# A change to a kernel

A Trainium2 kernel in raw Bass. Each change is traced through the code before it is run; then its result is given, and at the end why.

## The inputs

From the reference program:

~~~python
D_MODEL = 1024
BATCH = 1
SEQ = 128
DEPTH = 2
DEC_BATCH = 1
DEC_SEQ = 512
PAST_LEN = 128
GRID_W = 64
BLOCK = 128
A_HEADS = 8
A_KV_HEADS = 2
A_HEAD_DIM = 64
WINDOW = 128
B_HEADS = 4
B_DK = 128
B_DV = 128
CHUNK = 64
SHORT_CONV = 3
C_HEADS = 8
C_Q_LORA = 384
C_KV_LORA = 256
C_NOPE = 128
C_ROPE = 64
C_V = 128
D_FF = 2816
FFN_CONV = 3
ROPE_BASE = 10000.0
EPS = 1e-6
N_MOD = 6
A_Q = A_HEADS * A_HEAD_DIM
A_KV = A_KV_HEADS * A_HEAD_DIM
B_QK = B_HEADS * B_DK
B_VW = B_HEADS * B_DV
B_CONV_CH = 2 * B_QK + B_VW
EVEN_IN = A_Q + 2 * A_KV + B_CONV_CH + B_VW + 4 * B_HEADS
EVEN_OUT = A_Q + B_VW
ODD_IN = C_Q_LORA + C_KV_LORA + C_ROPE
kernel_name = "hybrid_diffusion_prefix_trunk_step"
~~~

The reference program's inputs, by name, type and shape:

~~~text
x_prompt: float32 [1, 128, 1024]
x_sample: float32 [1, 512, 1024]
cache_attn_k: float32 [1, 1, 128, 2, 64]
cache_attn_v: float32 [1, 1, 128, 2, 64]
state_delta_fwd: float32 [1, 1, 4, 128, 128]
state_delta_bwd: float32 [1, 1, 4, 128, 128]
cache_mla_ckv: float32 [1, 1, 128, 256]
cache_mla_kpe: float32 [1, 1, 128, 64]
c: float32 [1, 1024]
c_ctx: float32 [1024]
w_mod: float32 [2, 1024, 6144]
b_mod: float32 [2, 6144]
norm_pre: float32 [2, 2, 1024]
norm_post: float32 [2, 2, 1024]
ffn_w_up: float32 [2, 1024, 5632]
ffn_conv: float32 [2, 3, 5632]
ffn_w_down: float32 [2, 2816, 1024]
ev_w_in: float32 [1, 1024, 2832]
ev_conv: float32 [1, 3, 1536]
ev_a_log: float32 [1, 2, 4]
ev_dt_bias: float32 [1, 2, 4]
ev_sink: float32 [1, 8]
ev_out_norm: float32 [1, 128]
ev_w_out: float32 [1, 1024, 1024]
od_w_in: float32 [1, 1024, 704]
od_q_norm: float32 [1, 384]
od_kv_norm: float32 [1, 256]
od_w_q_up: float32 [1, 384, 1536]
od_w_kv_up: float32 [1, 256, 2048]
od_w_out: float32 [1, 1024, 1024]
~~~

## The kernel

This version passes the check below. Parts that the changes do not touch are left out, as marked.

~~~python
from contextlib import ExitStack
import numpy as np
import concourse.bass as bass
from concourse import mybir
ALU = mybir.AluOpType
ACT = mybir.ActivationFunctionType
AX_X = mybir.AxisListType.X
F32 = mybir.dt.float32
F32R = mybir.dt.float32r
P = 128
D = 1024
KD = D // P
PROMPT, SAMPLE, PAST = 128, 512, 128
P0, S0 = 1, 130
TW = 644
HW = TW // 2
CONDS = ((0, P0, P0 + PROMPT), (1, S0, S0 + SAMPLE))
# ... lines 18 to 20 left out
A_HEADS, A_HD = 8, 64
A_Q, A_KV = 512, 128
B_HEADS = 4
C_HEADS, C_Q, C_KV, C_NOPE, C_ROPE, C_V = 8, 384, 256, 128, 64, 128
D_FF = 2816
FCH = D_FF // P
FH = FCH // 2
EPS = 1e-6
BIG = 1e30
LEVELS = 7
KMAX = FH
V_C, V_PRE, V_POST, V_ECONV, V_QN, V_KVN, V_ON = 0, 16, 48, 80, 116, 119, 121
# ... lines 33 to 37 left out
def shape_constants():
    i = np.arange(P)
    row, col = i[:, None], i[None, :]
# ... lines 41 to 74 left out
def build(nc, a, outs):
    BL = block_table()
    N0_EVEN_IN, N0_EVEN_OUT, N0_FFN0 = 0, 23, 31
    N0_ODD_IN = N0_FFN0 + 2 * (2 * FH + KD)
    N0_ODD_H = N0_ODD_IN + 6
    N0_ODD_OUT = N0_ODD_H + 28
# ... lines 81 to 85 left out
    def S(name):
        if name not in sems:
            sems[name] = stack.enter_context(nc.semaphore(name))
        return sems[name]
    NORMS = (("pre00", KD, 1), ("l2", 8, 8), ("on", 4, 4), ("post00", KD, 1), ("pre01", KD, 1), ("post01", KD, 1),
             ("pre10", KD, 1), ("cq", C_Q // P, 1), ("ckv", C_KV // P, 1), ("post10", KD, 1), ("pre11", KD, 1),
             ("post11", KD, 1))
    CHUNKS = {name: k for name, k, _ in NORMS}
# ... lines 94 to 108 stand in the diff
    at = [0]
    def al(n):
        return -(-n // 8) * 8
    def region(n):
# ... lines 113 to 117 left out
    R_X = region(KD * TW)
    R_H = region(2 * KD * TW)
    R_G = region(2 * al(FH * TW))
    R_F = region(KD * TW)
    R_RAW = region(2 * KMAX * P)
    R_W = region(4 * KMAX * P)
# ... lines 124 to 126 left out
    R_MOD = region(2 * 96 + 4 * 16 + 4 * 16)
# ... lines 128 to 131 left out
    X = place("x_t", [KD, TW], R_X)
    Hh = place("h_hi", [KD, TW], R_H, F32R)
    Hl = place("h_lo", [KD, TW], R_H + KD * TW, F32R)
    Gh = place("g_hi", [FH, TW], R_G, F32R)
    Gl = place("g_lo", [FH, TW], R_G + al(FH * TW), F32R)
    F = place("f_t", [KD, TW], R_F)
    RAW = [place(f"w_raw{s}", [KMAX, P], R_RAW + s * KMAX * P) for s in range(2)]
    WH = [place(f"w_hi{s}", [KMAX, P], R_W + s * KMAX * P, F32R) for s in range(2)]
    WL = [place(f"w_lo{s}", [KMAX, P], R_W + (2 + s) * KMAX * P, F32R) for s in range(2)]
    CT = place("consts", [N_CONST, P], R_CONST)
    VC = place("vec_cols", [512], R_VC)
    MOD = [place(f"mod{l}", [96], R_MOD + 96 * l) for l in range(2)]
    PA = [[place(f"pre_gain{l}{i}", [16], R_MOD + 192 + 16 * (2 * l + i)) for i in range(2)] for l in range(2)]
    PG = [[place(f"post_gain{l}{i}", [16], R_MOD + 256 + 16 * (2 * l + i)) for i in range(2)] for l in range(2)]
    EPSC = place("eps", [8], R_EPS)
    def tslot(name, i, shape=None):
        return place(name, shape or [TW], R_T + i * al(TW))
# ... lines 149 to 155 stand in the diff
    GP = tslot("gated", 5)
    MWS = [place("w_shift", [KD, D], R_H), place("w_scale", [KD, D], R_G + NT * D)]
    XR = [place(f"x_rows{t}", [D], R_G + D * t) for t in range(NT)]
    MROW0 = place("mod_first_rows", [2 * D], R_T + 1024)
# ... lines 160 to 208 left out
    ASM = place("attn_small", [256], R_T + 3072)
# ... lines 210 to 239 left out
    CSM = place("c_small", [256], R_T + 2560)
    ROT = place("rotated", [512], R_T + 2816)
    PS = stack.enter_context(nc.psum_tensor("ps", [P, 8 * 512], F32))
    def bank(b, n=512, p=P):
        return PS[0:p, b * 512:b * 512 + n]
# ... lines 245 to 250 left out
    IDENT, ONES = const(C_ID), const(C_ONES)
    w_hi, w_lo, proj_done = S("w_hi_written"), S("w_lo_written"), S("proj_done")
    evac_a, evac_v = S("evacuated_a"), S("evacuated_v")
    def before(n, by_vector):
        return sum((name in ("even_out", "down", "odd_out")) == by_vector for name, _ in BL[:n])
    def evacuated(n):
        by_vector = before(n + 1, True) > before(n, True)
        return (evac_v if by_vector else evac_a), before(n + 1, by_vector)
# ... lines 259 to 293 left out
    def row(m, j):
        return m[:, j, :] if isinstance(j, int) else m[:, bass.ds(j, 1), :].rearrange("p o c -> p (o c)")
# ... lines 296 to 303 left out
    def att_copy_a(act, u):
        t, h = ALLU[u]
        c0, c1 = att_local(t)
# ... lines 307 to 316 left out
    with stack:
        block = stack.enter_context(nc.Block())
        @block.sync
        def _(sp):
# ... lines 321 to 323 left out
            def load(n, src, slot=None, k=None):
                slot = n % 2 if slot is None else slot
# ... lines 326 to 385 left out
            for l, first, count, done in ((0, 2 * D, 8, 0), (1, 0, 12, 16)):
# ... lines 387 to 391 left out
                with sp.Fori(1, count) as i:
                    for s in range(2):
                        sp.wait_ge(S("mod_rows_done"), 2 * i + (4 + done + s - 1))
# ... lines 395 to 398 left out
            def ffn_loads(l):
                for half in range(2):
                    n0, j0 = N0_FFN[l] + half * (2 * FH + KD), half * FH
                    with sp.Fori(0, FH) as j:
                        for b in range(2):
                            load(n0 + b + 2 * j, up_v[l][:, :, bass.ds(j * P + (b * D_FF + j0 * P), P)],
                                 slot=(n0 + b) % 2, k=KD)
                    n1 = n0 + 2 * FH
                    with sp.Fori(0, KD // 2) as i:
                        for b in range(2):
                            load(n1 + b + 2 * i, down_v[l][:, j0:j0 + FH, bass.ds(i * 2 * P + b * P, P)],
                                 slot=(n1 + b) % 2, k=FH)
# ... lines 411 to 417 stand in the diff
            for c in range(2, 5):
                load(N0_ODD_IN + c, oin_v[:, :, c * P:(c + 1) * P])
            load_two(N0_ODD_IN + 5, [oin_v[:, :, 640:704]] * 2)
            for h in range(C_HEADS):
                nr, nq, nk, nv = odd_blocks(h)
                c0 = h * (C_NOPE + C_ROPE)
                if h % 2 == 0:
                    c1 = c0 + C_NOPE
# ... lines 426 to 429 left out
                if h == 0:
                    sp.wait_ge(S("c_out_rows"), 2)
                    sp.dma_start(new_ckv[0, 0].rearrange("t (k c) -> t k c", c=P), CROW[:, :, :]).then_inc(S("out_written"), 16)
                    sp.dma_start(new_kpe[0, 0], KROW[:, 0:64]).then_inc(S("out_written"), 16)
# ... lines 434 to 436 left out
            for t in range(NT):
                sp.wait_ge(S("y_rows_a"), t + 1)
                sp.wait_ge(S("y_rows_v"), t + 1)
                dst = y_prompt[0] if t == 0 else y_sample[0, (t - 1) * P:t * P, :]
                sp.dma_start(dst, XR[t][:, :]).then_inc(S("out_written"), 16)
            sp.wait_ge(S("out_written"), 16 * (2 + 2 + 2 + NT))
        @block.gpsimd
        def _(pool):
            def lo(n, slot=None, k=None):
                slot = n % 2 if slot is None else slot
                k = BL[n][1] if k is None else k
                pool.wait_ge(w_hi, n + 1)
                pool.tensor_tensor(WL[slot][:, 0:k, :], RAW[slot][:, 0:k, :], WH[slot][:, 0:k, :].bitcast(F32),
                                   ALU.subtract).then_inc(w_lo, 1)
            def zero_gaps(sem, *matrices):
                for x in matrices:
                    pool.memset(x[:, :, 0:1], 0.0)
                    pool.memset(x[:, :, P0 + PROMPT:S0], 0.0)
# ... lines 455 to 465 stand in the diff
                    pool.wait_ge(S("x_turned"), 2 * NT)
                    pool.memset(QKV[:, :, 0:1], 0.0)
                    pool.memset(QKV[:, :, TW - 1:TW], 0.0).then_inc(S("qkv_edges"), 1)
# ... lines 469 to 510 left out
            for n in range(N0_EVEN_OUT, N0_EVEN_OUT + 8):
                lo(n + 2)
            def ffn(l):
                pool.wait_ge(proj_done, N0_FFN[l])
                zero_gaps(S(f"gap_zeroed{l}"), *H2)
                for x in (Gh, Gl):
                    x = x[:, :, :].bitcast(F32)
# ... lines 518 to 523 stand in the diff
                    def body(j, ks):
                        for b in range(2):
                            lo(n0 + 2 + b + 2 * j, slot=(n0 + b) % 2, k=ks)
                        pool.wait_ge(S("g_hi_written"), c0 + 1 + j)
                        pool.tensor_tensor(row(Gl, j)[:, 1:643], GP[:, 1:643], row(Gh, j)[:, 1:643].bitcast(F32),
                                           ALU.subtract).then_inc(S("g_lo_written"), 1)
                    with pool.Fori(0, FH - 1) as j:
                        body(j, KD)
                    body(FH - 1, FH)
                    n1 = n0 + 2 * FH
                    with pool.Fori(0, KD // 2 - 1) as i:
                        for b in range(2):
                            lo(n1 + 2 + b + 2 * i, slot=(n1 + b) % 2, k=FH)
                    for n in (n1 + KD, n1 + KD + 1):
# ... lines 538 to 546 stand in the diff
                slot = n % 2 if slot is None else slot
                k = BL[n][1] if k is None else k
                act.wait_ge(w_landed[slot], landed_by(n) if landed is None else landed)
                if not isinstance(n, int) or n >= 2:
                    act.wait_ge(proj_done, n - 1)
                act.activation(WH[slot][:, 0:k, :], RAW[slot][:, 0:k, :], ACT.Copy).then_inc(w_hi, 1)
            def squares(tag, src, ready, count):
                for k in range(count):
                    ready(k)
                    if k >= 2:
                        act.wait_ge(*of("sum", tag, k - 1))
# ... lines 558 to 579 stand in the diff
            for t in range(NT):
                act.wait_ge(S("x_turned"), 2 * t + 1)
                act.activation(X[:, 0:4, TILES[t]:TILES[t] + P], bank(6).rearrange("p (k c) -> p k c", c=P),
                               ACT.Copy).then_inc(S("x_evac_a"), 1)
            act.wait_ge(S("mod_ready"), 1)
# ... lines 585 to 593 stand in the diff
                b = 2 * (n % 2)
                c = n - 6
                if n < 6:
                    act.activation(halves(QA[:, n, :]), pair(b), ACT.Copy).then_inc(evac_a, 1)
                elif n < 18:
# ... lines 599 to 601 left out
                    act.activation(halves(U[c % 2][:, :]), pair(b), ACT.Copy).then_inc(S("e_u"), 1)
                    act.activation(halves(Y[c % 2][:, :]), pair(b), ACT.Copy,
                                   scale=VC[:, V_ECONV + 12 + c:V_ECONV + 13 + c]).then_inc(evac_a, 1)
# ... lines 605 to 609 left out
                elif n == 22:
                    act.activation(halves(AB[0:16, :]), pair(b, p=16), ACT.Copy).then_inc(evac_a, 1)
# ... lines 612 to 691 left out
            for t in range(NT):
                act.wait_ge(S("va_turned"), t + 1)
                act.activation(AV[:, t, :], bank(6 + t % 2, P), ACT.Copy).then_inc(S("v_rows"), 1)
            def att_out(i, sem):
                t = ATT[i]
                act.wait_ge(S("oa_turned"), i + 1)
                act.activation(Hh[:, 0:4, TILES[t]:TILES[t] + P], q4(bank(6)), ACT.Copy).then_inc(S(sem), 1)
            for u, (t, h) in enumerate(ALLU):
                s = u % 2
                c0, c1 = att_local(t)
# ... lines 702 to 704 left out
                act.activation(PR[s][:, c0:c1], SM[s][:, c0:c1], ACT.Exp, bias=ASM[:, 64 + u:65 + u],
                               scale=A_HD ** -0.5, accum_out=ASM[:, 128 + u:129 + u]).then_inc(S("a_exp"), 1)
                act.activation(ASM[:, 192 + u:193 + u], SNK[:, h:h + 1], ACT.Exp, bias=ASM[:, 64 + u:65 + u]
                               ).then_inc(S("a_sink"), 1)
                if u >= 1:
                    att_copy_a(act, u - 1)
                if h == 3 and t != ATT[0]:
# ... lines 712 to 724 stand in the diff
                    c0 = FH * (2 * l + half)
                    v0 = V_FCONV + (3 * l + 1) * 2 * FCH + half * FH
                    def body(j, ks):
                        c = c0 + j
                        for b in range(2):
                            n = n0 + b + 2 * j
                            slot = (n0 + b) % 2
                            act.wait_ge(proj_done, n + 1)
# ... lines 733 to 737 left out
                            act.activation(halves(U[b][:, :]), pair(2 * slot), ACT.Copy).then_inc(S("f_u"), 1)
# ... lines 739 to 742 left out
                        act.wait_ge(S("f_gated"), c + 1)
                        act.activation(row(Gh, j)[:, 1:643], GP[:, 1:643], ACT.Copy).then_inc(S("g_hi_written"), 1)
                    body(0, KD)
                    with act.Fori(1, FH - 1) as j:
# ... lines 747 to 766 stand in the diff
            for m in range(6):
                n = N0_ODD_IN + m
                act.wait_ge(proj_done, n + 1)
                hi(n + 2)
                dst = CQ[:, m, :] if m < 3 else CKV[:, m - 3, PAST:KW] if m < 5 else KPT[:, PAST:KW]
                act.activation(halves(dst), pair(2 * (n % 2)), ACT.Copy).then_inc(evac_a, 1)
                if m == 2:
                    squares("cq", lambda k: CQ[:, k, :], lambda k: act.wait_ge(*evacuated(N0_ODD_IN + k)), 3)
                    rstd("cq", C_Q)
                    for k in range(3):
                        act.wait_ge(S("cq_scaled"), k + 1)
                        act.activation(CQh[:, k, :], CQ[:, k, :], ACT.Copy).then_inc(S("cq_hi"), 1)
            act.wait_ge(*evacuated(N0_ODD_IN + 4))
            act.wait_ge(*of("stat", "cq", 1))
            squares("ckv", lambda k: CKV[:, k, PAST:KW], lambda k: act.wait_ge(S("cq_scaled"), 3), 2)
            rstd("ckv", C_KV)
            for k in range(2):
                act.wait_ge(S("ckv_scaled"), k + 1)
                act.activation(CKh[:, k, :], CKV[:, k, :], ACT.Copy).then_inc(S("ckv_hi"), 1)
# ... lines 786 to 798 left out
            def odd_turned_copy(u):
# ... lines 800 to 804 left out
                if t != 0:
                    act.activation(CPT[s][:, 512:640], PS[:, CTP + 512:CTP + 640], ACT.Copy).then_inc(S("c_pt7"), 1)
                w = P if t == 0 else 512
                act.activation(CPT[s][:, 0:w], PS[:, CTP:CTP + w], ACT.Copy).then_inc(S("c_pt"), 1)
            head_evac(0)
            for u, (h, t) in enumerate(ODDU):
# ... lines 811 to 817 left out
                act.activation(CP[s][:, 0:w], PS[:, CSC:CSC + w], ACT.Exp, bias=CSM[:, 64 + u:65 + u],
                               scale=(C_NOPE + C_ROPE) ** -0.5, accum_out=CSM[:, 128 + u:129 + u]).then_inc(S("c_exp"), 1)
                if u >= 2:
                    odd_out_hi(act, u - 2)
                if t == ATT[1] and h + 1 < C_HEADS:
                    head_evac(h + 1)
# ... lines 824 to 835 stand in the diff
        @block.vector
        def _(dve):
            steps = {}
            def step(ins, signal="dve_step"):
                steps[signal] = steps.get(signal, 0) + 1
                ins.then_inc(S(signal), 1)
                dve.wait_ge(S(signal), steps[signal])
            def sums(tag, count):
                for k in range(count):
                    dve.wait_ge(*of("sq", tag, k + 1))
                    if k == 0:
                        dve.tensor_copy(ACC[:, :], SQ[0][:, :]).then_inc(S("norm_sum"), 1)
                    else:
# ... lines 849 to 888 stand in the diff
                                       VC[:, V_BMOD + 48 * l + m0:V_BMOD + 48 * l + m1].unsqueeze(2).broadcast_to([P, m1 - m0, 2]),
                                       ALU.add))
            def gains(l, i, part, signal="dve_step"):
                dst, vec, op = ((PA, V_PRE, ALU.add), (PG, V_POST, ALU.mult))[part - 1]
                m0 = 2 * 8 * (3 * i + part)
                v0 = vec + (2 * l + i) * 8
                step(dve.scalar_tensor_tensor(
# ... lines 896 to 902 left out
            dve.tensor_copy(VC[:, 0:122], bank(4, 122)).then_inc(S("vec_cols"), 1)
# ... lines 904 to 958 left out
            for r in range(NT):
                n0, t0 = LEVELS * r, (LEVELS - 1) * r
# ... lines 961 to 981 left out
                for lv in range(1, LEVELS):
# ... lines 983 to 992 left out
                    if lv == 1:
                        for c in range(2):
# ... lines 995 to 1000 left out
                            col = P - 1 if c == 0 else 0
# ... lines 1002 to 1092 left out
            for u, (t, h) in enumerate(ALLU):
                s = u % 2
                c0, c1 = att_local(t)
# ... lines 1096 to 1098 left out
                dve.tensor_tensor_reduce(SM[s][:, c0:c1], PS[:, 512 * s + c0:512 * s + c1],
                                         CT[:, C_AMASK:C_AMASK + 4, :].rearrange("p a b -> p (a b)")[:, c0:c1],
                                         1.0, SNK8[:, h:h + 1], ALU.add, ALU.max, ASM[:, u:u + 1]).then_inc(S("a_rowmax"), 1)
                dve.wait_ge(S("a_rowmax"), u + 1)
                dve.tensor_scalar(ASM[:, 64 + u:65 + u], ASM[:, u:u + 1], -A_HD ** -0.5, None, ALU.mult).then_inc(S("a_max"), 1)
# ... lines 1104 to 1115 left out
            mod_columns(1, 0, 48, 7, 352 + 64)
            for l in range(2):
                for i in range(2):
# ... lines 1119 to 1128 stand in the diff
                    c0 = FH * (2 * l + half)
                    v0 = V_FCONV + 3 * l * 2 * FCH + half * FH
                    def body(j):
                        c = c0 + j
                        for b in range(2):
                            dve.wait_ge(evac_a, before(n0, False) + b + 1 + 2 * j)
                            y, u = Y[b], U[b]
                            dve.scalar_tensor_tensor(y[:, 1:643], u[:, 0:642], vcol(v0 + b * FCH, j), y[:, 1:643],
                                                     ALU.mult, ALU.add).then_inc(S(f"f_conv{b}"), 1)
# ... lines 1138 to 1143 left out
                        if not (isinstance(j, int) and c == 0):
                            dve.wait_ge(S("g_lo_written"), c)
                        dve.tensor_tensor(GP[:, 1:643], SILU_A[:, 1:643], Y[1][:, 1:643], ALU.mult).then_inc(S("f_gated"), 1)
                    body(0)
                    with dve.Fori(1, FH) as j:
                        body(j)
# ... lines 1150 to 1155 stand in the diff
                            m = 2 * i + b
                            dve.wait_ge(proj_done, n1 + b + 1 + 2 * i)
                            if half == 0:
                                dve.tensor_copy(halves(row(F, m)), pair(2 * slot)).then_inc(evac_v, 1)
# ... lines 1160 to 1172 stand in the diff
            for k in range(3):
                dve.scalar_tensor_tensor(CQ[:, k, :], CQ[:, k, :], VC[:, V_QN + k:V_QN + k + 1], RST[:, :], ALU.mult, ALU.mult
                                         ).then_inc(S("cq_scaled"), 1)
            for k in range(3):
                dve.wait_ge(S("cq_hi"), k + 1)
                dve.tensor_tensor(CQl[:, k, :], CQ[:, k, :], CQh[:, k, :].bitcast(F32), ALU.subtract).then_inc(S("cq_lo"), 1)
            sums("ckv", 2)
            dve.wait_ge(*of("rstd", "ckv", 1))
            for k in range(2):
                dve.scalar_tensor_tensor(CKV[:, k, PAST:KW], CKV[:, k, PAST:KW], VC[:, V_KVN + k:V_KVN + k + 1], RST[:, :],
                                         ALU.mult, ALU.mult).then_inc(S("ckv_scaled"), 1)
            for k in range(2):
                dve.wait_ge(S("ckv_hi"), k + 1)
                dve.tensor_tensor(CKl[:, k, :], CKV[:, k, :], CKh[:, k, :].bitcast(F32), ALU.subtract).then_inc(S("ckv_lo"), 1)
            dve.wait_ge(S("c_out_turned"), 1)
            dve.tensor_copy(CROW[:, :, :], bank(6, 256).rearrange("p (k c) -> p k c", c=P)).then_inc(S("c_out_rows"), 1)
# ... lines 1189 to 1197 left out
            def odd_lo(u):
                h, t = ODDU[u]
                dve.wait_ge(S("c_out_hi"), u + 1)
                dve.tensor_tensor(Hl[:, h, TILES[t]:TILES[t] + P], COUT, Hh[:, h, TILES[t]:TILES[t] + P].bitcast(F32),
                                  ALU.subtract).then_inc(S("c_out_lo"), 1)
            for u, (h, t) in enumerate(ODDU):
# ... lines 1204 to 1211 left out
                step(dve.reciprocal(CSM[:, 192 + u:193 + u], CSM[:, 128 + u:129 + u]))
                dve.tensor_scalar(CP[s][:, 0:w], CP[s][:, 0:w], CSM[:, 192 + u:193 + u], None, ALU.mult).then_inc(S("c_normed"), 1)
                if u >= 2:
                    odd_lo(u - 2)
                if h % 2 == 1 and t == 0 and h + 1 < C_HEADS:
# ... lines 1217 to 1227 stand in the diff
        @block.tensor
        def _(pe):
            def split_mm(outs, w_of, x_of, ks):
                last = None
                for k in range(ks):
                    for p, (wi, xi) in enumerate(((0, 0), (0, 1), (1, 0))):
                        for i, out in enumerate(outs):
# ... lines 1235 to 1237 left out
            def proj(n, x, slot=None, k=None, width=HW, free=None):
                slot = n % 2 if slot is None else slot
                k = BL[n][1] if k is None else k
                pe.wait_ge(w_lo, n + 1)
                if free is None:
                    free = [evacuated(n - 2)] if n >= 2 else []
                for sem, value in free:
                    pe.wait_ge(sem, value)
                w = (WH[slot], WL[slot])
                b = 2 * slot
                split_mm([bank(b, width), bank(b + 1, width)], lambda kk, i: w[i][:, kk, :],
                         lambda kk, i, hf: x[i][:, kk, hf * width:(hf + 1) * width], k).then_inc(proj_done, 1)
            def stat(sem, src, b=4):
                for hf in range(2):
                    last = pe.matmul(bank(b + hf, HW), ONES, src[:, hf * HW:(hf + 1) * HW], start=True, stop=True)
                last.then_inc(sem, 1)
# ... lines 1254 to 1259 stand in the diff
                for k in range(KD):
                    last = pe.matmul(bank(b, n, 2), SCX[:, k:16:8], w[:, k, c0:c0 + n], start=(k == 0), stop=(k == KD - 1))
                last.then_inc(S("mod_rows_done"), 1)
            def mod_turn(q, rows, n, b, c0):
                pe.wait_ge(S("mod_rows"), q + 1)
                for j in range(n):
                    last = turn(PS[:, b * 512 + c0 + 2 * j:b * 512 + c0 + 2 * j + 2], rows[0:2, P * j:P * j + P], 2)
# ... lines 1267 to 1272 left out
            for t in range(NT):
                for part, sem in ((0, "x_evac_a"), (1, "x_evac_v")):
                    if t:
                        pe.wait_ge(S(sem), t)
                    for k in range(4):
                        last = turn(PS[:, (6 + part) * 512 + P * k:(6 + part) * 512 + P * k + P],
                                    XR[t][:, (4 * part + k) * P:(4 * part + k + 1) * P])
                    last.then_inc(S("x_turned"), 1)
            pe.wait_ge(S("silu_c"), 1)
            for q in range(4):
                pe.wait_ge(S(f"mod_landed{2 + q}"), 16)
                mod_part(MWS[q // 2], 512 * (q % 2), 512, q)
            for q in range(4):
# ... lines 1286 to 1296 stand in the diff
                    pe.wait_ge(*of("ln", "l2", c - 1))
                pe.wait_ge(*of("sq", "l2", c + 1))
                stat(S("norm_stat"), SQ[c % 2], 4 + 2 * (c % 2))
            pe.wait_ge(*evacuated(22))
            pe.wait_ge(*of("ln", "l2", 8))
# ... lines 1302 to 1305 left out
            for t in range(NT):
                for kind, sem in ((1, "k_tok"), (2, "v_tok")):
                    if t >= 2:
                        pe.wait_ge(S(sem), t - 1)
# ... lines 1310 to 1323 left out
            for r in range(NT):
                n0 = LEVELS * r
# ... lines 1326 to 1477 left out
            pe.wait_ge(S("o_attn_gaps"), 1)
            for m in range(8):
                proj(N0_EVEN_OUT + m, H)
# ... lines 1481 to 1490 stand in the diff
                    pe.wait_ge(S("g_lo_written"), FH * (2 * l + half + 1))
                    n1 = n0 + 2 * FH
                    with pe.Fori(0, KD // 2) as i:
                        for b in range(2):
# ... lines 1495 to 1510 stand in the diff
            norm_stat("ckv")
            pe.wait_ge(*evacuated(N0_ODD_IN + 5))
            pe.matmul(bank(7), const(C_SWAP), KPT[:, PAST + S0:PAST + S0 + SAMPLE], start=True, stop=True).then_inc(S("k_swapped"), 1)
# ... lines 1514 to 1518 left out
            def head_proj(h):
# ... lines 1520 to 1530 left out
                slot = nv % 2
# ... lines 1532 to 1594 left out
                    head_proj(u // 5 + 1)
                if u % 10 == 9 and u < 39:
                    rope_swap((u + 1) // 10)
            pe.wait_ge(S("c_out_lo"), len(ODDU))
# ... lines 1599 to 1608 stand in the diff
                        pe.wait_ge(S(sem), t)
                    for k in range(4):
                        last = turn(hb(6 + part, k), X[:, 4 * part + k, TILES[t]:TILES[t] + P])
                    last.then_inc(S("y_turned"), 1)
# ... lines 1613 to 1618 left out
def kernel(**inputs):
# ... lines 1620 to 1624 left out
    ins = {name: nc.dram_tensor(f"in_{name}", v.shape, mybir.dt.from_np(v.dtype), kind="ExternalInput").ap()
# ... lines 1626 to 1630 left out
~~~

## The check

Each version is built for the chip and then run in the instruction-level simulator with its race detector on. The run must end, and the outputs must be finite and agree with the reference within bounds. A version can fail by a data race, a semaphore race, a deadlock, NaN or inf, wrong values, a read of memory that it has not written, or a refusal by the build. The simulator fills memory that was never written with NaN and refuses most reads of bytes that still belong to an earlier tile.

## Change 1, to the kernel above

~~~diff
--- before.py
+++ after.py
@@ -94,15 +94,22 @@
     def of(kind, tag, n):
         before = NORMS[:[name for name, _, _ in NORMS].index(tag)]
         if kind in ("stat", "ln", "rstd"):
-            base = sum(s for _, _, s in before)
+            base = sum(s for name, _, s in before if kind != "stat" or not name.startswith("pre"))
         elif kind == "sq":
             base = sum(k for _, k, _ in before)
         elif kind == "sum":
-            base = sum(k for _, k, s in before if s == 1)
-        else:
-            group = "post" if kind in ("delta", "x") else "pre"
-            base = sum(2 * k for name, k, _ in before if name.startswith(group))
+            base = sum(k for name, k, s in before if s == 1 and not name.startswith("pre"))
+        elif kind in EACH:
+            base = EACH[kind][1] * sum(name.startswith(EACH[kind][0]) for name, _, _ in before)
         return S(f"norm_{kind}"), base + n
+    POOL_X = (2, 5)
+    EACH = {"scaled": ("pre", 2 * KD), "hh": ("pre", 2 * KD), "part": ("pre", KD), "hl_v": ("pre", KD), "hl_p": ("pre", KD),
+            "fs": ("post", KD), "delta_v": ("post", KD - 2), "x_v": ("post", KD - 2), "delta_p": ("post", 2), "x_p": ("post", 2)}
+    def x_ready(tag, k):
+        by_pool = k in POOL_X
+        return of("x_p" if by_pool else "x_v", tag, sum((j in POOL_X) == by_pool for j in range(k + 1)))
+    def h_ready(tag, k):
+        return of("hl_p" if k % 2 else "hl_v", tag, 2 * (k // 2) + 2)
     def both(kind, c, n):
         return S(kind), 2 * n - 1 + c
     BASE = 16512
@@ -149,7 +156,7 @@
     SQ = [tslot("sq0", 0), tslot("sq1", 1)]
     ACC = tslot("sq_sum", 2)
     RST = tslot("rstd", 3)
-    TN = [tslot("scaled0", 4), tslot("scaled1", 5)]
+    TN = [tslot("scaled0", 4), tslot("scaled1", 5), tslot("scaled2", 2)]
     U = [tslot("u0", 0), tslot("u1", 1)]
     Y = [tslot("conv0", 2), tslot("conv1", 3)]
     SILU_A = tslot("silu_a", 4)
@@ -411,7 +418,8 @@
             ffn_loads(0)
             for c in range(2):
                 load(N0_ODD_IN + c, oin_v[:, :, c * P:(c + 1) * P])
-            sp.wait_ge(*of("x", "post01", 2 * KD))
+            for k in (KD - 1, POOL_X[-1]):
+                sp.wait_ge(*x_ready("post01", k))
             sp.dma_start(CROW[:, :, :], a["cache_mla_ckv"][0, 0].rearrange("t (k c) -> t k c", c=P)).then_inc(S("side_landed"), 16)
             for r in range(2):
                 sp.dma_start(KROW[:, 64 * r:64 * r + 64], a["cache_mla_kpe"][0, 0]).then_inc(S("side_landed"), 16)
@@ -455,11 +463,29 @@
                     last = pool.memset(x[:, :, S0 + SAMPLE:TW], 0.0)
                 last.then_inc(sem, 1)
             H2 = (Hh[:, :, :].bitcast(F32), Hl[:, :, :].bitcast(F32))
+            def post_norm(tag):
+                pool.wait_ge(*of("rstd", tag, 1))
+                for n, k in enumerate(POOL_X):
+                    if n:
+                        pool.wait_ge(*of("x_p", tag, n))
+                    pool.wait_ge(*of("fs", tag, k + 1))
+                    pool.tensor_tensor(TN[2][:, :], F[:, k, :], RST[:, :], ALU.mult).then_inc(S("norm_delta_p"), 1)
+                    pool.wait_ge(*of("delta_p", tag, n + 1))
+                    pool.tensor_tensor(X[:, k, :], X[:, k, :], TN[2][:, :], ALU.add).then_inc(S("norm_x_p"), 1)
+            def pre_norm(tag, l, i):
+                for k in range(1, KD, 2):
+                    for q, c0, c1 in CONDS:
+                        col = 2 * (3 * i * 8 + k) + q
+                        pool.wait_ge(*of("hh", tag, 2 * k + q + 1))
+                        pool.scalar_tensor_tensor(Hl[:, k, c0:c1], TN[k % 3][:, c0:c1], MOD[l][:, col:col + 1],
+                                                  Hh[:, k, c0:c1].bitcast(F32), ALU.add, ALU.subtract
+                                                  ).then_inc(S("norm_hl_p"), 1)
             pool.memset(EPSC[:, :], EPS).then_inc(S("eps_set"), 1)
             pool.wait_ge(S("mod_rows_done"), 4)
             zero_gaps(S("gap_zeroed_e"), *H2)
             lo(0)
             lo(1)
+            pre_norm("pre00", 0, 0)
             for n in range(N0_EVEN_IN, N0_EVEN_IN + 23):
                 lo(n + 2)
                 if n == 2:
@@ -518,6 +544,8 @@
                     pool.memset(x[:, :, 0:1], 0.0)
                     last = pool.memset(x[:, :, TW - 1:TW], 0.0)
                 last.then_inc(S(f"g_edges{l}"), 1)
+                post_norm(f"post{l}0")
+                pre_norm(f"pre{l}1", l, 1)
                 for half in range(2):
                     n0 = N0_FFN[l] + half * (2 * FH + KD)
                     c0 = FH * (2 * l + half)
@@ -538,9 +566,12 @@
                         if n < len(BL):
                             lo(n)
             ffn(0)
+            post_norm("post01")
+            pre_norm("pre10", 1, 0)
             for n in range(N0_ODD_IN + 2, N0_FFN[1] + 2):
                 lo(n)
             ffn(1)
+            post_norm("post11")
         @block.scalar
         def _(act):
             def hi(n, slot=None, k=None, landed=None):
@@ -558,22 +589,40 @@
                     act.activation(SQ[k % 2][:, 0:TW], src(k), ACT.Square).then_inc(S("norm_sq"), 1)
             def rstd(tag, features):
                 act.wait_ge(*of("stat", tag, 1))
+                inverse_root(tag, features)
+            def inverse_root(tag, features):
                 act.activation(halves(RST[:, :]), pair(4), ACT.Ln, scale=1.0 / features, bias=EPSC[:, 0:1]
                                ).then_inc(S("norm_ln"), 1)
                 act.wait_ge(*of("ln", tag, 1))
                 act.activation(RST[:, :], RST[:, :], ACT.Exp, scale=-0.5).then_inc(S("norm_rstd"), 1)
-            def pre_norm(tag, l, i, ready):
-                squares(tag, lambda k: X[:, k, :], ready, KD)
-                rstd(tag, D)
+            def pre_norm(tag, l, i, ready, between=None):
+                for k in range(KD):
+                    ready(k)
+                    if k >= 2:
+                        act.wait_ge(*of("part", tag, k - 1))
+                    act.activation(SQ[k % 2][:, :], X[:, k, :], ACT.Square).then_inc(S("norm_sq"), 1)
+                if between:
+                    between()
+                act.wait_ge(*of("part", tag, KD))
+                inverse_root(tag, D)
                 for k in range(KD):
                     for q, c0, c1 in CONDS:
                         act.wait_ge(*of("scaled", tag, 2 * k + q + 1))
                         col = 2 * (3 * i * 8 + k) + q
-                        act.activation(Hh[:, k, c0:c1], TN[k % 2][:, c0:c1], ACT.Identity,
+                        act.activation(Hh[:, k, c0:c1], TN[k % 3][:, c0:c1], ACT.Identity,
                                        bias=MOD[l][:, col:col + 1]).then_inc(S("norm_hh"), 1)
-            def post_norm(tag, n0):
-                squares(tag, lambda k: F[:, k, :], lambda k: act.wait_ge(*evacuated(n0 + k)), KD)
-                rstd(tag, D)
+            def f_chunk(tag, l, i, m, b, evac):
+                act.wait_ge(*evac)
+                if not (isinstance(m, int) and m < 2):
+                    sem, value = of("sum", tag, b - 1)
+                    act.wait_ge(sem, value + m - b)
+                act.activation(SQ[b][:, :], row(F, m), ACT.Square).then_inc(S("norm_sq"), 1)
+                sem, value = of("sq", tag, b + 1)
+                act.wait_ge(sem, value + m - b)
+                for q, c0, c1 in CONDS:
+                    gain = PG[l][i][:, 2 * m + q:2 * m + q + 1] if isinstance(m, int) else PG[l][i][:, bass.ds(2 * m + q, 1)]
+                    last = act.activation(row(F, m)[:, c0:c1], row(F, m)[:, c0:c1], ACT.Copy, scale=gain)
+                last.then_inc(S("norm_fs"), 1)
             act.preload_act_table_set("natural_log_exp_and_others")
             act.wait_ge(S("vec_cols"), 2)
             act.activation(SCE[:, :], VC[:, 0:16], ACT.Exp, scale=-1.0).then_inc(S("exp_c"), 1)
@@ -585,9 +634,10 @@
             act.wait_ge(S("x_evac_a"), NT)
             act.wait_ge(S("x_evac_v"), NT)
             act.wait_ge(S("eps_set"), 1)
-            pre_norm("pre00", 0, 0, lambda k: None)
-            hi(0)
-            hi(1)
+            def first_blocks():
+                hi(0)
+                hi(1)
+            pre_norm("pre00", 0, 0, lambda k: None, first_blocks)
             for n in range(23):
                 act.wait_ge(proj_done, n + 1)
                 hi(n + 2)
@@ -712,13 +762,14 @@
                     att_out(ATT.index(t) - 1, "oa_hi")
             att_copy_a(act, len(ALLU) - 1)
             att_out(NT - 1, "oa_hi")
-            def out_proj(n0):
+            def out_proj(n0, tag, l):
+                act.preload_act_table_set("natural_log_exp_and_others")
                 for m in range(8):
                     act.wait_ge(proj_done, n0 + m + 1)
                     hi(n0 + m + 2)
-            out_proj(N0_EVEN_OUT)
-            act.preload_act_table_set("natural_log_exp_and_others")
-            post_norm("post00", N0_EVEN_OUT)
+                    f_chunk(tag, l, 0, m, m % 2, evacuated(n0 + m))
+                rstd(tag, D)
+            out_proj(N0_EVEN_OUT, "post00", 0)
             def ffn(l):
                 for half in range(2):
                     n0 = N0_FFN[l] + half * (2 * FH + KD)
@@ -747,20 +798,27 @@
                         body(j, KD)
                     body(FH - 1, FH)
                     n1 = n0 + 2 * FH
+                    tag = f"post{l}1"
+                    if half:
+                        act.preload_act_table_set("natural_log_exp_and_others")
                     with act.Fori(0, KD // 2 - 1) as i:
                         for b in range(2):
                             act.wait_ge(proj_done, n1 + b + 1 + 2 * i)
                             hi(n1 + b + 2 + 2 * i, slot=(n1 + b) % 2, k=FH, landed=landed_by(n1 + b + 2) + 16 * i)
+                            if half:
+                                f_chunk(tag, l, 1, 2 * i + b, b, (evac_v, before(n1, True) + b + 1 + 2 * i))
                     for b in range(2):
                         n = n1 + KD - 2 + b
                         act.wait_ge(proj_done, n + 1)
                         if n + 2 < len(BL):
                             hi(n + 2)
-            pre_norm("pre01", 0, 1, lambda k: act.wait_ge(*of("x", "post00", 2 * k + 2)))
+                        if half:
+                            f_chunk(tag, l, 1, KD - 2 + b, b, evacuated(n))
+                    if half:
+                        rstd(tag, D)
+            pre_norm("pre01", 0, 1, lambda k: act.wait_ge(*x_ready("post00", k)))
             ffn(0)
-            act.preload_act_table_set("natural_log_exp_and_others")
-            post_norm("post01", N0_ODD_IN - KD)
-            pre_norm("pre10", 1, 0, lambda k: act.wait_ge(*of("x", "post01", 2 * k + 2)))
+            pre_norm("pre10", 1, 0, lambda k: act.wait_ge(*x_ready("post01", k)))
             act.wait_ge(S("c_ctx_turned"), 1)
             act.activation(CKV[:, :, 0:PAST], bank(6, 256).rearrange("p (k c) -> p k c", c=P), ACT.Copy).then_inc(S("c_ctx"), 1)
             act.activation(KPT[:, 0:PAST], PS[:, 6 * 512 + 256:6 * 512 + 384], ACT.Copy).then_inc(S("c_ctx"), 1)
@@ -824,12 +882,9 @@
             odd_turned_copy(len(ODDU) - 1)
             odd_out_hi(act, len(ODDU) - 2)
             odd_out_hi(act, len(ODDU) - 1)
-            out_proj(N0_ODD_OUT)
-            post_norm("post10", N0_ODD_OUT)
-            pre_norm("pre11", 1, 1, lambda k: act.wait_ge(*of("x", "post10", 2 * k + 2)))
+            out_proj(N0_ODD_OUT, "post10", 1)
+            pre_norm("pre11", 1, 1, lambda k: act.wait_ge(*x_ready("post10", k)))
             ffn(1)
-            act.preload_act_table_set("natural_log_exp_and_others")
-            post_norm("post11", len(BL) - KD)
             for t in range(NT):
                 act.wait_ge(S("y_turned"), 2 * t + 1)
                 act.activation(XR[t][:, 0:512], bank(6), ACT.Copy).then_inc(S("y_rows_a"), 1)
@@ -849,40 +904,35 @@
                         dve.wait_ge(*of("sum", tag, k))
                         dve.tensor_tensor(ACC[:, :], ACC[:, :], SQ[k % 2][:, :], ALU.add).then_inc(S("norm_sum"), 1)
             def pre_norm(tag, l, i):
-                sums(tag, KD)
                 dve.wait_ge(*of("rstd", tag, 1))
                 def lo(k):
                     for q, c0, c1 in CONDS:
                         col = 2 * (3 * i * 8 + k) + q
                         dve.wait_ge(*of("hh", tag, 2 * k + q + 1))
-                        dve.scalar_tensor_tensor(Hl[:, k, c0:c1], TN[k % 2][:, c0:c1], MOD[l][:, col:col + 1],
+                        dve.scalar_tensor_tensor(Hl[:, k, c0:c1], TN[k % 3][:, c0:c1], MOD[l][:, col:col + 1],
                                                  Hh[:, k, c0:c1].bitcast(F32), ALU.add, ALU.subtract
-                                                 ).then_inc(S("norm_hl"), 1)
+                                                 ).then_inc(S("norm_hl_v"), 1)
                 for k in range(KD):
+                    if k >= 3:
+                        dve.wait_ge(*h_ready(tag, k - 3))
                     for q, c0, c1 in CONDS:
-                        if k >= 2:
-                            dve.wait_ge(*of("hl", tag, 2 * (k - 2) + q + 1))
-                        dve.scalar_tensor_tensor(TN[k % 2][:, c0:c1], X[:, k, c0:c1], PA[l][i][:, 2 * k + q:2 * k + q + 1],
+                        dve.scalar_tensor_tensor(TN[k % 3][:, c0:c1], X[:, k, c0:c1], PA[l][i][:, 2 * k + q:2 * k + q + 1],
                                                  RST[:, c0:c1], ALU.mult, ALU.mult).then_inc(S("norm_scaled"), 1)
-                    if k >= 1:
+                    if k % 2 == 1:
                         lo(k - 1)
-                lo(KD - 1)
-            def post_norm(tag, l, i):
-                sums(tag, KD)
+            def post_norm(tag):
                 dve.wait_ge(*of("rstd", tag, 1))
-                for k in range(KD + 1):
-                    if k < KD:
-                        for q, c0, c1 in CONDS:
-                            if k >= 2:
-                                dve.wait_ge(*of("x", tag, 2 * (k - 2) + q + 1))
-                            dve.scalar_tensor_tensor(TN[k % 2][:, c0:c1], F[:, k, c0:c1],
-                                                     PG[l][i][:, 2 * k + q:2 * k + q + 1], RST[:, c0:c1],
-                                                     ALU.mult, ALU.mult).then_inc(S("norm_delta"), 1)
-                    if k >= 1:
-                        for q, c0, c1 in CONDS:
-                            dve.wait_ge(*of("delta", tag, 2 * (k - 1) + q + 1))
-                            dve.tensor_tensor(X[:, k - 1, c0:c1], X[:, k - 1, c0:c1], TN[(k - 1) % 2][:, c0:c1], ALU.add
-                                              ).then_inc(S("norm_x"), 1)
+                mine = [k for k in range(KD) if k not in POOL_X]
+                for n in range(len(mine) + 1):
+                    if n < len(mine):
+                        if n >= 2:
+                            dve.wait_ge(*of("x_v", tag, n - 1))
+                        dve.wait_ge(*of("fs", tag, mine[n] + 1))
+                        dve.tensor_tensor(TN[n % 2][:, :], F[:, mine[n], :], RST[:, :], ALU.mult).then_inc(S("norm_delta_v"), 1)
+                    if n >= 1:
+                        k = mine[n - 1]
+                        dve.wait_ge(*of("delta_v", tag, n))
+                        dve.tensor_tensor(X[:, k, :], X[:, k, :], TN[(n - 1) % 2][:, :], ALU.add).then_inc(S("norm_x_v"), 1)
             def mod_columns(l, m0, m1, b, c0):
                 step(dve.tensor_tensor(MOD[l][:, 2 * m0:2 * m1].rearrange("p (m q) -> p m q", q=2),
                                        PS[:, b * 512 + c0:b * 512 + c0 + 2 * (m1 - m0)].rearrange("p (m q) -> p m q", q=2),
@@ -1119,10 +1169,18 @@
                     if (l, i) != (0, 0):
                         gains(l, i, 1)
                     gains(l, i, 2)
-            def out_evac(n0):
+            def add_square(tag, m, b):
+                sem, value = of("sq", tag, b + 1)
+                dve.wait_ge(sem, value + m - b)
+                sem, value = of("sum", tag, b)
+                dve.wait_ge(sem, value + m - b)
+                dve.tensor_tensor(ACC[:, :], ACC[:, :], SQ[b][:, :], ALU.add).then_inc(S("norm_sum"), 1)
+            def out_evac(n0, tag):
+                step(dve.memset(ACC[:, :], 0.0))
                 for m in range(8):
                     dve.wait_ge(proj_done, n0 + m + 1)
                     dve.tensor_copy(halves(F[:, m, :]), pair(2 * ((n0 + m) % 2))).then_inc(evac_v, 1)
+                    add_square(tag, m, m % 2)
             def ffn(l):
                 for half in range(2):
                     n0 = N0_FFN[l] + half * (2 * FH + KD)
@@ -1150,6 +1208,8 @@
                     n1 = n0 + 2 * FH
                     if half == 1:
                         dve.wait_ge(evac_v, before(n1, True))
+                        dve.wait_ge(S("g_lo_written"), FH * (2 * l + half + 1))
+                        step(dve.memset(ACC[:, :], 0.0))
                     def down(i):
                         for b in range(2):
                             slot = (n1 + b) % 2
@@ -1160,13 +1220,14 @@
                             else:
                                 dve.tensor_tensor(halves(row(F, m)), pair(2 * slot), halves(row(F, m)), ALU.add
                                                   ).then_inc(evac_v, 1)
+                                add_square(f"post{l}1", m, b)
                     with dve.Fori(0, KD // 2) as i:
                         down(i)
-            out_evac(N0_EVEN_OUT)
-            post_norm("post00", 0, 0)
+            out_evac(N0_EVEN_OUT, "post00")
+            post_norm("post00")
             pre_norm("pre01", 0, 1)
             ffn(0)
-            post_norm("post01", 0, 1)
+            post_norm("post01")
             pre_norm("pre10", 1, 0)
             sums("cq", 3)
             dve.wait_ge(*of("rstd", "cq", 1))
@@ -1217,11 +1278,11 @@
                     rope_q((h + 1) // 2)
             odd_lo(len(ODDU) - 2)
             odd_lo(len(ODDU) - 1)
-            out_evac(N0_ODD_OUT)
-            post_norm("post10", 1, 0)
+            out_evac(N0_ODD_OUT, "post10")
+            post_norm("post10")
             pre_norm("pre11", 1, 1)
             ffn(1)
-            post_norm("post11", 1, 1)
+            post_norm("post11")
             for t in range(NT):
                 dve.wait_ge(S("y_turned"), 2 * t + 2)
                 dve.tensor_copy(XR[t][:, 512:1024], bank(7)).then_inc(S("y_rows_v"), 1)
@@ -1254,6 +1315,29 @@
             def norm_stat(tag):
                 pe.wait_ge(*of("sum", tag, CHUNKS[tag]))
                 stat(S("norm_stat"), ACC)
+            def pre_stat(tag):
+                for k in range(KD):
+                    pe.wait_ge(*of("sq", tag, k + 1))
+                    for hf in range(2):
+                        last = pe.matmul(bank(4 + hf, HW), ONES, SQ[k % 2][:, hf * HW:(hf + 1) * HW], start=(k == 0),
+                                         stop=(k == KD - 1))
+                    last.then_inc(S("norm_part"), 1)
+            def first_pair(n, tag):
+                pe.wait_ge(w_lo, n + 2)
+                if n >= 2:
+                    pe.wait_ge(*evacuated(n - 2))
+                    pe.wait_ge(*evacuated(n - 1))
+                for k in range(KD):
+                    pe.wait_ge(*h_ready(tag, k))
+                    for b in range(2):
+                        slot = (n + b) % 2
+                        for p, (wi, xi) in enumerate(((0, 0), (0, 1), (1, 0))):
+                            for hf in range(2):
+                                last = pe.matmul(bank(2 * slot + hf, HW), (WH, WL)[wi][slot][:, k, :],
+                                                 (Hh, Hl)[xi][:, k, hf * HW:(hf + 1) * HW], start=(k == 0 and p == 0),
+                                                 stop=(k == KD - 1 and p == 2))
+                        if k == KD - 1:
+                            last.then_inc(proj_done, 1)
             def turn(out, src, rows=P):
                 return pe.transpose(out, src, IDENT[0:rows, 0:rows])
             def mod_part(w, c0, n, b):
@@ -1286,11 +1370,10 @@
                 mod_turn(q, MROW0[:, 512 * q:512 * q + 512], 4, 5, 8 * q)
             H = (Hh, Hl)
             pe.wait_ge(S("mod_ready"), 1)
-            norm_stat("pre00")
-            pe.wait_ge(*of("rstd", "pre00", 1))
+            pre_stat("pre00")
             pe.wait_ge(S("gap_zeroed_e"), 1)
-            pe.wait_ge(*of("hl", "pre00", 2 * KD))
-            for n in range(23):
+            first_pair(0, "pre00")
+            for n in range(2, 23):
                 proj(n, H)
             for c in range(8):
                 if c >= 2:
@@ -1481,10 +1564,11 @@
             def ffn(l, tag):
                 pe.wait_ge(S(f"gap_zeroed{l}"), 1)
                 pe.wait_ge(S(f"g_edges{l}"), 1)
-                pe.wait_ge(*of("hl", tag, 2 * KD))
                 for half in range(2):
                     n0 = N0_FFN[l] + half * (2 * FH + KD)
-                    with pe.Fori(0, FH) as j:
+                    if half == 0:
+                        first_pair(n0, tag)
+                    with pe.Fori(1 - half, FH) as j:
                         for b in range(2):
                             proj(n0 + b + 2 * j, H, slot=(n0 + b) % 2, k=KD,
                                  free=[(evac_v, before(n0, True) - 1 + b), (evac_a, before(n0, False) - 1 + b + 2 * j)])
@@ -1495,16 +1579,16 @@
                             proj(n1 + b + 2 * i, (Gh, Gl), slot=(n1 + b) % 2, k=FH,
                                  free=[(evac_a, before(n1, False) - 1 + b), (evac_v, before(n1, True) - 1 + b + 2 * i)])
             norm_stat("post00")
-            norm_stat("pre01")
+            pre_stat("pre01")
             ffn(0, "pre01")
             norm_stat("post01")
-            norm_stat("pre10")
+            pre_stat("pre10")
             pe.wait_ge(S("side_landed"), 16 * 10)
             for k in range(2):
                 turn(hb(6, k), CROW[:, k, :])
             turn(hb(6, 2), KROW[:, :]).then_inc(S("c_ctx_turned"), 1)
-            pe.wait_ge(*of("hl", "pre10", 2 * KD))
-            for m in range(6):
+            first_pair(N0_ODD_IN, "pre10")
+            for m in range(2, 6):
                 proj(N0_ODD_IN + m, H)
                 if m == 4:
                     norm_stat("cq")
@@ -1599,10 +1683,11 @@
             for m in range(8):
                 proj(N0_ODD_OUT + m, H)
             norm_stat("post10")
-            norm_stat("pre11")
+            pre_stat("pre11")
             ffn(1, "pre11")
             norm_stat("post11")
-            pe.wait_ge(*of("x", "post11", 2 * KD))
+            for k in (KD - 1, POOL_X[-1]):
+                pe.wait_ge(*x_ready("post11", k))
             for t in range(NT):
                 for part, sem in ((0, "y_rows_a"), (1, "y_rows_v")):
                     if t:
~~~

### Trace

1. Hunks in order.
- `of`: new bases for `stat` and `sum`; new kinds through `EACH`; `POOL_X`, `x_ready` and `h_ready` are added.
- `TN` gains slot 2, the bytes of `ACC` and `Y[0]`.
- `sp`: the `CROW` load waits on `x_ready` instead of `x`.
- Pool: `post_norm` handles chunks 2 and 5; `pre_norm` writes odd chunks of `Hl`.
- Scalar: `pre_norm` squares run against `norm_part`; `f_chunk` squares F and scales it by PG in place; `hi(0)` and `hi(1)` move earlier; table preloads move.
- Vector: sums are spread over evacuation (`add_square`, memset of `ACC`); `post_norm` is full width; even chunks of `Hl` stay here.
- Tensor: `pre_stat` accumulates in banks 4 and 5; `first_pair` works chunk by chunk; the FFN loop starts at `1 - half`.

2. Semaphore bases. `norm_sum` is now raised only by post norms (8 each), cq (3) and ckv (2). Its base skips `pre` names and those with s != 1, so post01 starts at 8 and cq at 16. `norm_stat` skips pre norms, which raise `norm_part` instead, while `ln` and `rstd` still count all. Per pre norm the code raises 16 `scaled`, 16 `hh`, 8 `part`, 8 `hl_v` (4 chunks × 2 conditions) and 8 `hl_p`. Per post norm it raises 8 `fs`, 6+6 vector and 2+2 Pool increments. All match `EACH`. `h_ready(k)` asks 2*(k//2)+2: for k=5, 6 on `hl_p`, which is chunks 1, 3 and 5. `x_ready(7)` asks 6 on `x_v`; `x_ready(5)` asks 2 on `x_p`. Each of these counters has one engine raising it, so no second writer can meet a wait.

3. `TN[2]` against `ACC`. Can Pool's first `TN[2]` write hit a live sum? Pool waits `rstd`, which follows Ln, which follows `norm_stat`, raised by the matmuls that read `ACC`. Vector's adds precede that through `sum`. Can Vector's pre-norm write of `TN[2]` at k=2 meet Pool's last post-norm read? Vector waits `rstd` of the pre norm; that needs all eight squares, and Square k=5 waits `x_p` 2. Closed by `lambda k: act.wait_ge(*x_ready("post00", k))`.

4. Rotation of three TN slots. k=0 to 2 write freely; `lo(0)` runs at k=1. k=3 waits `h_ready(0)`, already issued. k=4 waits Pool's chunk 1; k=5 waits `lo(2)`, issued at k=3; k=7 waits `lo(4)`, issued at k=5, and then runs `lo(6)`. Each `hl` waits its own `hh`, so the Scalar read of that slot has ended as well. No wait points at a later instruction of its own queue.

5. `pre_stat`. `SQ[k%2]` is rewritten after `part` k-1, i.e. chunk k-2 consumed. Banks 4 and 5 each hold one group, with start only at k=0. The first overwrite of either bank must follow the preceding Ln: the first `sq` of a pre norm comes after Scalar waited `ln`, and for pre00 after `mod_ready`, behind Vector's bank 5 read. Ln waits `part` 8, so no read meets a write.
The Trainium skill's PSUM page says `first_mm` clears a bank's bits in the written quadrants, so interleaved groups that each use it must sit apart. `first_pair` keeps its four outputs in banks 0 to 3, one group each.

6. `first_pair`. For n=31 it waits `w_lo` 33 and both out-block evacuations. Chunk k is read after both conditions of `hl`. `proj_done` rises once per block, b=0 first, at k=7. Pool's `lo(n0), lo(n0+1)` for the FFN come from the out loop's `lo(n + 2)`, before `post_norm`, so the weights do not depend on the blocked part. The FFN loop then goes 1..10 in half 0 and 0..10 in half 1. For pre00, Scalar issues `hi(0)` and `hi(1)` before inverse root, and Pool's `lo(0)` and `lo(1)` precede its `pre_norm`. The load side is left out.

7. `f_chunk` in the FFN. First trip m=0: waits `evac_v` before(n1)+1 and `sum` base-1, at once. m=1: `sum` base. m=2: base+1, so `SQ[0]` was added. The last chunks m=6 and 7 use ints, with the same value base+m-1. Vector waits `sq` base+m+1 and `sum` base+m before adding. Does this loop lock? Scalar's order is `proj_done`, `hi(n+2)`, evacuation wait; Vector evacuates before it waits for `sq`. The tensor queue needs only evacuation and weights. No cycle.
The in-place Copy follows a `sq` wait, so Square has read F. `fs` is on the second Copy; the skill's ScalarE queue is strict FIFO, which covers the first.

8. Gaps. Post norm now updates X at columns 0, 129, 642 and 643 too. FFN output there can be non-zero through the convolution. X there is finite, reaches only that column of the statistics, and H is written only over CONDS. Output tiles use TILES, outside the gaps. F values and RST (with eps) are finite.

9. `ACC` memsets. FFN half 1: Vector waits `g_lo_written` of all 11 trips, so Y[0]'s readers are finished. Odd out: `odd_lo` of the last unit waits `c_out_hi`, after the last product. Even out: the memset comes before any `proj_done` wait, and slot 2 may hold attention buffers. Vector's lines after the last row maximum are left out; what is printed after them is the mod columns and gains. No conflict can be shown from the printed lines.

10. Other reads. PG is written by `step`ped gains before any evacuation that Scalar waits on. MOD reaches Pool through `hh`. RST is rewritten only after all `x` increments. The old slot reuse by Y[0] and cq's `ACC` follows `proj_done`, raised after every `h_ready`. `CROW` waits both x counters. Pool's new operands are all SBUF, which the ban on GpSimd PSUM access allows.

11. Weighing. No fault stands. The riskiest new access is Pool's use of slot 2, closed by the `x_ready` waits and `rstd`; the remaining doubt is the early memset of `ACC` in the even out projection, beside unprinted attention lines. The forecast is a pass.

Verdict before the run: it passes the check (chance of passing: 78 in 100).

### Result

The version was refused by the build.

~~~text
ValueError: I-708: Engine Pool is invalid for TensorScalarPtr instruction. Must be DVE. A scalar_tensor_tensor runs only on the Vector engine (DVE), and the compiler refuses the program. Use nc.vector.scalar_tensor_tensor
  line 1713, in kernel: build(nc, ins, outs)
  line 451, in build: @block.gpsimd
  line 488, in _: pre_norm("pre00", 0, 0)
  line 480, in pre_norm: pool.scalar_tensor_tensor(Hl[:, k, c0:c1], TN[k % 3][:, c0:c1], MOD[l][:, col:col + 1],
~~~

## Trying a fix

The message names the Pool call in `pre_norm`, reached from `pre_norm("pre00", 0, 0)`: `scalar_tensor_tensor` builds a TensorScalarPtr instruction, which must be DVE. The change moved the odd chunks of `Hl` to Pool and copied Vector's call with it. Lines 480, 488, 451 and 1713 are its traceback. The build stops at that first call, so nothing is known of waits or values, and `pre01`, `pre10` and `pre11` would come through the same line. No other printed Pool line uses this call. A repair on Pool alone has to form (TN + MOD column) - Hh with instructions that Pool accepts, and round as before. Giving the odd chunks back to Vector would undo the split. `pool.tensor_tensor` is already used, so two of them serve: an add with the column broadcast, in place in TN, then the subtraction. The second reads what the first wrote, possibly still in flight, so a counted wait must stand between them.

~~~diff
--- before.py
+++ after.py
@@ -105,4 +105,5 @@
     POOL_X = (2, 5)
     EACH = {"scaled": ("pre", 2 * KD), "hh": ("pre", 2 * KD), "part": ("pre", KD), "hl_v": ("pre", KD), "hl_p": ("pre", KD),
+            "biased": ("pre", KD),
             "fs": ("post", KD), "delta_v": ("post", KD - 2), "x_v": ("post", KD - 2), "delta_p": ("post", 2), "x_p": ("post", 2)}
     def x_ready(tag, k):
@@ -478,7 +479,10 @@
                         col = 2 * (3 * i * 8 + k) + q
                         pool.wait_ge(*of("hh", tag, 2 * k + q + 1))
-                        pool.scalar_tensor_tensor(Hl[:, k, c0:c1], TN[k % 3][:, c0:c1], MOD[l][:, col:col + 1],
-                                                  Hh[:, k, c0:c1].bitcast(F32), ALU.add, ALU.subtract
-                                                  ).then_inc(S("norm_hl_p"), 1)
+                        pool.tensor_tensor(TN[k % 3][:, c0:c1], TN[k % 3][:, c0:c1],
+                                           MOD[l][:, col:col + 1].broadcast_to([P, c1 - c0]), ALU.add
+                                           ).then_inc(S("norm_biased"), 1)
+                        pool.wait_ge(*of("biased", tag, 2 * (k // 2) + q + 1))
+                        pool.tensor_tensor(Hl[:, k, c0:c1], TN[k % 3][:, c0:c1], Hh[:, k, c0:c1].bitcast(F32),
+                                           ALU.subtract).then_inc(S("norm_hl_p"), 1)
             pool.memset(EPSC[:, :], EPS).then_inc(S("eps_set"), 1)
             pool.wait_ge(S("mod_rows_done"), 4)
~~~

Pool is left with `tensor_tensor` on SBUF operands. Each `hh` wait ends Scalar's read before TN is changed, and `h_ready` holds Vector's next write of that slot. `norm_biased` rises 8 times per pre norm, the base that `EACH` gives. New risks are one more semaphore and the two-dimensional broadcast. A fault the refusal hid weighs more: the early memset of `ACC` in the even output projection stands beside attention lines that are left out. Chance of passing: 72 in 100.

The patched version passed the check.

The run confirms that the build accepts two `tensor_tensor` calls on Pool with the MOD column broadcast, and that counts, order and values pass; the patched version was not run on a chip. The patch cures the fault and keeps the odd chunks of `Hl` on Pool. It gives up the fused instruction: each condition now takes a second Pool instruction and a wait. The run reported no fault from the early memset of `ACC`.

## Why change 1 failed

The rule that decides the case is in the refusal: an opcode can be tied to one engine, and neither the operands nor their memory play a part in it. Before the change these lines were protected because the printed code issued this operation only through `dve.`, while Pool's printed lines used `tensor_tensor` and `memset`.

On a chip. The build refuses this version, so no program exists and nothing reaches a chip.

The trace in hindsight. Step 10 went wrong. It says "Pool's new operands are all SBUF, which the ban on GpSimd PSUM access allows". That tests the memory of the operands and never whether Pool may issue the instruction itself. Steps 4 and 6 had already treated Pool's `hl_p` writes as given. The printed code gave the hint: every other `scalar_tensor_tensor` shown carries the `dve.` prefix, while Pool's arithmetic is otherwise all `tensor_tensor`. That called for a doubt that step 10 never raised.

Step 11's "No fault stands" is therefore false: it names `TN[2]` as the riskiest new access and misses the one new opcode on Pool. Its remaining doubt, the early memset of `ACC`, was not borne out by the check of the patched version. Step 3's "needs all eight squares" holds, and the counts of step 2 recount correctly.

To carry over. When a change moves an instruction to another engine, check that this engine may issue that opcode, apart from whether its operands are in reachable memory. A `scalar_tensor_tensor` is refused on Pool, while the patch's `tensor_tensor` add and subtraction on SBUF operands are accepted there.
